# A change to a kernel

A Trainium2 kernel in raw Bass. Each change is traced through the code before it is run; then its result is given, and at the end why.

## The inputs

From the reference program:

~~~python
D_MODEL = 1024
BATCH = 1
SEQ = 256
DEPTH = 2
DEC_BATCH = 8
DEC_SEQ = 8
PAST_LEN = 2048
PAGE_SIZE = 128
A_HEADS = 8
A_HEAD_DIM = 64
A_WIDTH = A_HEADS * A_HEAD_DIM
DECAY_LORA = 64
AAA_LORA = 64
GATE_LORA = 128
A_PROJ = 3 * A_WIDTH + DECAY_LORA + AAA_LORA + GATE_LORA
B_BLOCKS = 8
B_WIDTH = 512
B_BLOCK = B_WIDTH // B_BLOCKS
CONV_W = 4
LRU_C = 8.0
C_HEADS = 4
C_KDIM = 128
C_VDIM = 128
C_KWIDTH = C_HEADS * C_KDIM
C_WIDTH = C_HEADS * C_VDIM
CHUNK = 64
N_IN = A_PROJ + 2 * B_WIDTH + 2 * C_KWIDTH + 2 * C_WIDTH + 3 * D_MODEL
D_FF = 2816
RMS_EPS = 1e-6
GN_EPS = 64e-5
kernel_name = 'hybrid_rwkv7_rglru_hgrn2_decode_step'
~~~

The reference program's inputs, by name, type and shape:

~~~text
x_prompt: float32 [1, 256, 1024]
x_sample: float32 [8, 8, 1024]
state_rwkv: float32 [2, 8, 8, 64, 64]
state_shift: float32 [2, 8, 1792]
state_lru: float32 [2, 8, 512]
state_conv: float32 [2, 8, 3, 512]
state_hgrn: float32 [2, 8, 4, 128, 128]
ffn1_pre_g: float32 [2, 1024]
ffn1_post_g: float32 [2, 1024]
ffn1_wg: float32 [2, 1024, 2816]
ffn1_wu: float32 [2, 1024, 2816]
ffn1_wd: float32 [2, 2816, 1024]
mix_pre_g: float32 [2, 1024]
mix_post_g: float32 [2, 1024]
w_in: float32 [2, 1024, 7936]
rwkv_mu: float32 [2, 1792]
rwkv_w0: float32 [2, 512]
rwkv_w2: float32 [2, 64, 512]
rwkv_a0: float32 [2, 512]
rwkv_a2: float32 [2, 64, 512]
rwkv_g2: float32 [2, 128, 512]
rwkv_k_k: float32 [2, 512]
rwkv_k_a: float32 [2, 512]
rwkv_r_k: float32 [2, 8, 64]
rwkv_ln_g: float32 [2, 512]
rwkv_ln_b: float32 [2, 512]
lru_conv_w: float32 [2, 4, 512]
lru_conv_b: float32 [2, 512]
lru_wa: float32 [2, 8, 64, 64]
lru_ba: float32 [2, 512]
lru_wx: float32 [2, 8, 64, 64]
lru_bx: float32 [2, 512]
lru_lam: float32 [2, 512]
hgrn_lb_logits: float32 [2, 512]
hgrn_norm_g: float32 [2, 512]
proj_a: float32 [2, 512, 1024]
proj_b: float32 [2, 512, 1024]
proj_c: float32 [2, 512, 1024]
w_out: float32 [2, 1024, 1024]
ffn2_pre_g: float32 [2, 1024]
ffn2_post_g: float32 [2, 1024]
ffn2_wg: float32 [2, 1024, 2816]
ffn2_wu: float32 [2, 1024, 2816]
ffn2_wd: float32 [2, 2816, 1024]
~~~

## The kernel

This version passes the check below. Parts that the changes do not touch are left out, as marked.

~~~python
from contextlib import ExitStack
import numpy as np
import concourse.bass as bass
from concourse import mybir
F32 = mybir.dt.float32
F32R = mybir.dt.float32r
U32 = mybir.dt.uint32
ALU = mybir.AluOpType
ACT = mybir.ActivationFunctionType
AX = mybir.AxisListType
P = 128
D = 1024
KD = D // P
L = 2
TP = 256
NB = 8
# ... lines 17 to 23 left out
BLK = 2048
# ... lines 25 to 27 left out
B_F1, B_A, B_B, B_C, B_G0, B_G1, B_PROJ, B_OUT, B_F2, NBLK = 0, 34, 42, 46, 54, 58, 66, 72, 76, 110
# ... lines 29 to 37 left out
NTURN = 2 * (B_G0 - B_B)
NLOAD = (NBLK - (B_G0 - B_B)) // 2
# ... lines 40 to 94 left out
def trunk(nc, xT, wstream, smallw, params, logits, consts, st_shift, st_rwkv, st_lru, st_conv, st_hgrn,
          yT, o_shift, o_rwkv, o_lru, o_conv, o_hgrn):
    ctx = ExitStack()
    with ctx:
# ... lines 99 to 107 left out
        split_store = nc.dram_tensor("split_store", (L * NTURN, P, 1024), F32).ap()
# ... lines 109 to 119 left out
        u, ulo = shared("u", KD, T, views=[("ulo", (KD * T,))])
# ... lines 121 to 144 left out
        gchunk = sb("gchunk", NCH - 1)
        gstream = sb("gstream", NB)
        ss2, wss = shared("ss2", 2, NB, CH, views=[("wss", (1024,))])
        ss, ssn = ss2[:, 0], ss2[:, 1]
        hs2, wha = shared("hs2", 2, NB, P, views=[("wha", (BLK,))])
        hs, hsn = hs2[:, 0], hs2[:, 1]
        shift_in = sb("shift_in", 14, NB)
        shift_out = sb("shift_out", 14, NB + 1)
        lru_in = sb("lru_in", 4, NB)
        lru_out = sb("lru_out", 4, NB + 1)
        conv_in = sb("conv_in", 4, NB, 3)
        conv_out = sb("conv_out", 4, NB + 1, 3)
        spc = sb("spc", 6, 4)
        ov, hfh, hfl, *whi, ovr = shared("ov", 64, T, views=[("hfh", (KF, T)), ("hfl", (KF, T)), ("whi0", (BLK,)), ("whi1", (BLK,))],
                                         whole=[("ovr", (64, T))])
        gs, h32 = ov[:, 60:62, :], ov[:, 62:64, :]
        gate, pbc, oa, lo = ov[:, 0:24, :], ov[:, 24:48, :], ov[:, 48:52, :], ov[:, 52:64, :]
        ob, oc = pbc[:, 0:4, :], pbc[:, 8:12, :]
        pa = gate[:, 0:14, :]
        logd, cum, cumm, kk0, kp, bb, gam, igam, gamm = (gate[:, 14 + i, :] for i in range(9))
        gate_in = gate[:, 23, :]
        xs, dd = pair[:, 0:3, :], pair[:, 3:6, :]
        kksq, rkr, nrm = (dd[:, i, :] for i in range(3))
        sqf = sq[:, :, :].rearrange("p a t -> p (a t)")
        hof = ho[:, :, :].rearrange("p a t -> p (a t)")
        def chunks(v):
            return v.rearrange("p (c s) -> p c s", c=NCH)
        abq = sqf.rearrange("p (c k s) -> p c k s", c=NCH, k=4)
        ao = [chunks(hof[:, 640 * i:640 * (i + 1)]) for i in range(2)]
        tinv, tinvt = chunks(hof[:, 1280:1920]), chunks(hof[:, 1920:2560])
        y_, ysq = (zs[:, :, :].rearrange("p c s -> p (c s)")[:, i * T:(i + 1) * T] for i in range(2))
        dev, sd = (ktok[:, :, :].rearrange("p c s -> p (c s)")[:, i * T:(i + 1) * T] for i in range(2))
        rsd = btok[:, :, :].rearrange("p c s -> p (c s)")[:, 0:T]
        def streams(v):
            return v.rearrange("p (b v) -> p b v", b=NB)
        ub = streams(zs[:, :, :].rearrange("p c s -> p (c s)")[:, 0:512])
        vb, tmpb = streams(hof[:, 0:512]), streams(hof[:, 640:1152])
        hq, hf, hk = xs[:, 0, :], xs[:, 1, :], xs[:, 2, :]
        pre, suf, gzs = dd[:, 0, :], dd[:, 1, :], dd[:, 2, :]
        qp, ks, att, sgq, sgf, sgz, osb, osq = (ho[:, i, :] for i in range(8))
        qps = qp, zs[:, :, :].rearrange("p c s -> p (c s)")[:, T:2 * T]
        kss = ks, ktok[:, :, :].rearrange("p c s -> p (c s)")[:, T:2 * T]
        vt3 = sqf[:, 0:384].rearrange("p (c v) -> p c v", c=3)
        kt3 = sqf[:, 384:768].rearrange("p (c v) -> p c v", c=3)
        hvb = streams(sqf[:, 768:1792])
        hst = sqf[:, 1792:2048].rearrange("p (b v) -> p b v", b=2)
        hv = ktok[:, :, :].rearrange("p c s -> p (c s)")[:, 0:T]
        hrt = zs[:, :, :].rearrange("p c s -> p (c s)")[:, 0:T]
        hrs = btok[:, :, :].rearrange("p c s -> p (c s)")[:, 0:T]
        XPW = 3 + TP + NB * (3 + TS)
        xp = pair[:, :, :].rearrange("p a t -> p (a t)")[:, 0:4 * XPW].rearrange("p (k n) -> p k n", k=4)
        xc, lr, li, la = gate[:, 8:12, :], sq[:, 4:8, :], ho[:, 0:4, :], ho[:, 4:8, :]
        lth, lb_, lge = lo[:, 0:4, :], lo[:, 4:8, :], lo[:, 8:12, :]
        merged = pbc[:, 12:20, :]
        wpc, wlt = (ovr[:, a:b, :].rearrange("p a t -> p (a t)") for a, b in ((24, 48), (60, 64)))
        branch_hi = [ovr[:, 52:56, :], ovr[:, 56:60, :], uh[:, 0:4, :]]
        branch_lo = [ovr[:, 48:52, :], ovr[:, 24:28, :], ovr[:, 32:36, :]]
        merged_hi, merged_lo = ovr[:, 24:32, :], ovr[:, 36:44, :]
        rooms = {"WA0": wha[:, 0:1024], "WA1": wha[:, 1024:2048], "WB0": whb[:, 0:1024], "WB1": whb[:, 1024:2048],
                 "U0": ulo[:, 0:1024], "U1": ulo[:, 1024:2048], "LO": wlt[:, 0:1024], "SS": wss[:, :],
                 "H0": whi[0][:, 0:1024], "H1": whi[0][:, 1024:2048]}
# ... lines 206 to 212 stand in the diff
            if h < H_A:
                return raw[j % 2][:, 0:KD * P].rearrange("p (k n) -> p k n", k=KD)
            if H_PROJ <= h < H_OUT:
                return raw[j % 2][:, :].rearrange("p (k n) -> p k n", k=4)[:, :, 256 * c:256 * c + 256]
            return raw[j % 2][:, :].rearrange("p (k n) -> p k n", k=KD)[:, :, P * c:P * c + P]
        def split_half(h):
            return [rooms[r].rearrange("p (k n) -> p k n", k=4 if H_PROJ <= h < H_OUT else KD) for r in HOMES[h]]
        dps = ctx.enter_context(nc.psum_tensor("dps", [P, 4, 512], F32))
        mx = ctx.enter_context(nc.psum_tensor("mx", [P, 4, 512], F32))
        mx01 = mx[:, 0:2, :].rearrange("p b n -> p (b n)")
        mx23 = mx[:, 2:4, :].rearrange("p b n -> p (b n)")
        names = """ones_loaded const_loaded lg_loaded prm_loaded prm_ready sw_loaded shift_loaded lru_loaded ss_loaded hs_loaded
        block_done full_done half_done half_hi half_lo branch_hi branch_lo merged_hi merged_lo x_new x_first uh_first u_first sq_ready sq_added sq_last first_done hi_ready lo_ready uh_ready sum_done rt_ready u_ready u_half u_full nh_ready nl_ready x_spilled x_back turn_done turn_hi presplit silu_ready h_ready
        lgexp_in lgexp_out zero_ready pa_ready lora_in_ready lora_act_ready lora_done lora_ready
        kk0_ready kksq_ready kn_done norm_ready rkr_ready rk_done rkv_ready cumm_ready gam_ready ve_ready
        e_ready abq_done abq_ready tok_done tok_ready ao_ready z_done z_ready tinv_done tinvt_done tinv_ready tinvt_ready
        p_done pn_ready u_done uc_ready s_done s_ready y_done ye_ready sp_done spn_ready sy_done su_done
        suc_ready sst_done ye4_ready yt_done yt_ready mean_done dev_ready devsq_ready var_done sd_ready oa_ready
        ss_stored ssn_ready shift_stored shift_out_ready
        xc_ready gelu_ready lg_done lgate_ready spln_ready lam_ready a_ready b2_ready bs_ready ob_ready
        lru_out_ready lru_stored
        hsig_ready hq_ready att_done qk_ready ht_done ht_ready hkt_ready hst1_done hst1_ready
        hb_ready hst_done o_done osq_ready om_done osd_ready oc_ready hs_stored hsn_ready
        merged_ready y_stored lru_free ss_free hs_free""".split()
        S = {n: sem(n) for n in names}
        x_loaded = [sem(f"x_loaded{j}") for j in range(4)]
        w_loaded = [sem("w_loaded0"), sem("w_loaded1")]
        pre_loaded, pre_hi, pre_lo, pre_stored, turn_loaded, low_loaded = (
            [sem(f"{n}{h}") for h in range(2)]
            for n in ("pre_loaded", "pre_hi", "pre_lo", "pre_stored", "turn_loaded", "low_loaded"))
        pair_free = [sem("pair_free0"), sem("pair_free1")]
        def pcol(name, i, n=1):
            a = PCOL[name]
            return prm[:, a + i:a + i + n] if isinstance(i, int) else prm[:, bass.ds(i + a, n)]
        def gain(l, name, i):
            a = PCOL[name] + i
            return prm_all[:, l, a:a + 1]
        def next_norm(l, f):
            if f == 0:
                return l, 1, "mix_pre_g"
            return (l + 1, 0, "ffn1_pre_g") if l < L - 1 else None
        def tiles_at(t, i, n):
            return t[:, i:i + n, :] if isinstance(i, int) else t[:, bass.ds(i, n), :]
        def tile_at(t, i):
            return t[:, i, :] if isinstance(i, int) else t[:, bass.ds(i, 1), :].rearrange("p a t -> p (a t)")
        def wait_block(eng, l, f, j):
            eng.wait_ge(S["block_done"], l * NFF + (j + (B_A * f + 3)))
        def wait_half(eng, l, h):
            eng.wait_ge(S["half_done"], l * NHALF + (h + 1))
        def wait_full(eng, l, j):
            eng.wait_ge(S["full_done"], l * (B_PROJ - B_G0) + (j - B_G0 + 1))
        def wait_turn(eng, l, g):
            eng.wait_ge(S["turn_done"], l * NTURN + (g + 1))
        def landed(l, pair):
            return (l * NLOAD + pair - ((B_G0 - B_B) // 2 if 2 * pair >= B_G0 else 0)) * 16 + 16
        block = ctx.enter_context(nc.Block())
        def product_at(li, c, n=1):
            if li == 1:
                return mx01[:, c * P:(c + n) * P]
            return mx[:, 1, c * P:(c + n) * P] if c < NCH - 1 else mx[:, 3, 0:P]
        @block.sync
        def _(sp):
            sp.dma_start(cst[:, 0:2 * P], consts[:, 0:2 * P]).then_inc(S["ones_loaded"], 16)
            for j in range(4):
                sp.dma_start(x[:, 2 * j:2 * j + 2, :], xT[:, 2 * j:2 * j + 2, :]).then_inc(x_loaded[j], 16)
            def load(l, i, b, s):
                sp.dma_start(raw[s][:, :], wstream[bass.ds(l * NBLK + i * 2 + (b + s), 1), :, :]
                             .rearrange("a p n -> (a p) n")).then_inc(w_loaded[s], 16)
            def raw_free(l, j):
                if j < B_A + 2:
                    sp.wait_ge(S["lo_ready"], l * NFF + (j + 1))
                elif j < B_B + 2 or j >= B_PROJ + 2:
                    sp.wait_ge(S["half_lo"], l * NHALF + (last_half(j - 2) + 1))
                else:
                    wait_full(sp, l, j - 2)
            for l in range(L):
                if l == 0:
                    for s in range(2):
                        load(0, 0, 0, s)
                    sp.dma_start(cst[:, 2 * P:NCONST], consts[:, 2 * P:NCONST]).then_inc(S["const_loaded"], 16)
                with sp.Fori(1 - l, B_A // 2) as i:
                    for s in range(2):
                        sp.wait_ge(S["lo_ready"], l * NFF + i * 2 + (s + 1))
                        load(l, i, 0, s)
                order = mixer_order()
                for j in range(B_A, B_B):
                    s = j % 2
                    raw_free(l, j)
                    load(l, 0, order[j - B_A] - s, s)
                    if j == B_A + 3:
                        sp.wait_ge(S["x_new"], l * 12 + 8)
                        sp.dma_start(yT, x[:, :, :]).then_inc(S["x_spilled"], 16)
                for g in range(NTURN):
                    if g < 2:
                        raw_free(l, B_B + g)
                    else:
                        wait_turn(sp, l, g - 2)
                    sp.dma_start(raw[g % 2][:, 0:1024],
                                 wstream[l * NBLK + order[B_B - B_A + g // 2], :, 1024 * (g % 2):1024 * (g % 2) + 1024])\
                        .then_inc(turn_loaded[g % 2], 16)
                    sp.wait_ge(S["presplit"], l * NTURN + g + 1)
                    sp.dma_start(parts[g % 2][:, 1024:2048].bitcast(F32), split_store[l * NTURN + g, :, :])\
                        .then_inc(low_loaded[g % 2], 16)
                for j in range(B_G0, B_F2 + 2):
                    if j < B_G0 + 2:
                        wait_turn(sp, l, NTURN - 2 + j - B_G0)
                    else:
                        raw_free(l, j)
                    load(l, 0, j - j % 2, j % 2)
                    if j == B_G0 + 1:
                        sp.wait_ge(S["x_spilled"], l * 16 + 16)
                        sp.dma_start(x[:, :, :], yT).then_inc(S["x_back"], 16)
                with sp.Fori(0, B_A // 2 - 1) as i:
                    for s in range(2):
                        sp.wait_ge(S["lo_ready"], l * NFF + i * 2 + (B_A + 2 + s + 1))
                        load(l, i, B_F2 + 2, s)
            for j in range(4):
                sp.wait_ge(S["x_new"], 3 * L * 4 + j + 1)
                sp.dma_start(yT[:, 2 * j:2 * j + 2, :], x[:, 2 * j:2 * j + 2, :]).then_inc(S["y_stored"], 16)
            sp.wait_ge(S["y_stored"], 64)
        @block.gpsimd
        def _(pool):
            pool.dma_start(prm_all[:, :, :], params.rearrange("l p n -> p l n")).then_inc(S["prm_loaded"], 16)
            pool.dma_start(lg[:, :, :], logits).then_inc(S["lg_loaded"], 16)
            nc.gpsimd.memset(E[:, :, :, :], 0.0).then_inc(S["zero_ready"], 1)
            nc.gpsimd.memset(YE[:, :, :], 0.0).then_inc(S["zero_ready"], 1)
            for free in ("lru_free", "ss_free", "hs_free"):
                pool.sem_inc(S[free], 1)
            def lay(t, l):
                return t[bass.ds(l, 1)]
            for l in range(L):
                pool.wait_ge(S["sum_done"], l * 6 + 1)
                pool.dma_start(sw[:, :, :], lay(smallw, l).rearrange("a p k n -> (a p) k n"))\
                    .then_inc(S["sw_loaded"], 16)
                pool.dma_start(shift_in[:, :, :], lay(st_shift, l).rearrange("a p k n -> (a p) k n"))\
                    .then_inc(S["shift_loaded"], 16)
                pool.dma_start(lru_in[:, :, :], lay(st_lru, l).rearrange("a p k n -> (a p) k n"))\
                    .then_inc(S["lru_loaded"], 16)
                pool.dma_start(conv_in[:, :, :, :].rearrange("p k b n -> p k (b n)"),
                               lay(st_conv, l).rearrange("a p k n -> (a p) k n")).then_inc(S["lru_loaded"], 16)
                order = mixer_order()[B_B - B_A:]
                for q in range(len(order) + 1):
                    for h in range(2):
# ... lines 356 to 369 stand in the diff
                                      pa[:, :, TP:T].rearrange("p k (b n) -> p k b n", b=NB)[:, :, :, TS - 1])\
                    .then_inc(S["shift_out_ready"], 1)
                pool.wait_ge(S["shift_out_ready"], l + 1)
                pool.dma_start(lay(o_shift, l).rearrange("a p k n -> (a p) k n"), shift_out[:, :, :])\
                    .then_inc(S["shift_stored"], 16)
                pool.wait_ge(S["shift_stored"], l * 16 + 16)
                for p in range(HP):
                    n = l * HP + p
                    pool.wait_ge(S["oa_ready"], n + 1)
                    pool.dma_start(ss[:, :, :], st_rwkv[bass.ds(n, 1)].rearrange("a p b v -> (a p) b v"))\
                        .then_inc(S["ss_loaded"], 16)
                    pool.wait_ge(S["ssn_ready"], n + 1)
                    pool.dma_start(o_rwkv[bass.ds(n, 1), :, 0:1, :].rearrange("a p b v -> (a p) (b v)"), st[:, 4, :])\
                        .then_inc(S["ss_stored"], 16)
                    pool.dma_start(o_rwkv[bass.ds(n, 1), :, 1:NB + 1, :].rearrange("a p b v -> (a p) b v"),
                                   ssn[:, :, :]).then_inc(S["ss_stored"], 16)
                    pool.wait_ge(S["ss_stored"], n * 32 + 32)
                    pool.sem_inc(S["ss_free"], 1)
                pool.wait_ge(S["lru_out_ready"], l + 1)
                pool.dma_start(lay(o_lru, l).rearrange("a p k n -> (a p) k n"), lru_out[:, :, :])\
                    .then_inc(S["lru_stored"], 16)
                pool.dma_start(lay(o_conv, l).rearrange("a p k n -> (a p) k n"),
                               conv_out[:, :, :, :].rearrange("p k b n -> p k (b n)")).then_inc(S["lru_stored"], 16)
                pool.wait_ge(S["lru_stored"], l * 32 + 32)
                pool.sem_inc(S["lru_free"], 1)
                for p in range(4):
                    n = l * 4 + p
                    pool.wait_ge(S["oc_ready"], n + 1)
                    pool.dma_start(hs[:, :, :], st_hgrn[bass.ds(n, 1)].rearrange("a p b v -> (a p) b v"))\
                        .then_inc(S["hs_loaded"], 16)
                    pool.wait_ge(S["hsn_ready"], n + 1)
                    pool.dma_start(o_hgrn[bass.ds(n, 1), :, 0:1, :].rearrange("a p b v -> (a p) (b v)"), hst[:, 1, :])\
                        .then_inc(S["hs_stored"], 16)
                    pool.dma_start(o_hgrn[bass.ds(n, 1), :, 1:NB + 1, :].rearrange("a p b v -> (a p) b v"),
                                   hsn[:, :, :]).then_inc(S["hs_stored"], 16)
                    pool.wait_ge(S["hs_stored"], n * 32 + 32)
                    pool.sem_inc(S["hs_free"], 1)
            pool.wait_ge(S["shift_stored"], 16 * L)
            pool.wait_ge(S["lru_stored"], 32 * L)
            pool.wait_ge(S["ss_stored"], 32 * HP * L)
            pool.wait_ge(S["hs_stored"], 32 * 4 * L)
        @block.tensor
        def _(pe):
            pe.sem_inc(S["block_done"], 2)
            pe.wait_ge(S["ones_loaded"], 16)
            def block_in(l, half, s):
                pe.wait_ge(w_loaded[s], landed(l, half))
            def pair_wait(l, qhalf, s):
                pe.wait_ge(pair_free[s], l * (NPAIR // 2) + qhalf + 1)
            def product(out, h, k, n0, src, first, last):
                wh, wl = split_half(h)
                hi, lo_ = src
                for i, (w, v) in enumerate(((wh, hi), (wh, lo_), (wl, hi))):
                    m = pe.matmul(out, w[:, k, n0:n0 + P], v[:, k, :], start=first and i == 0,
                                  stop=last and i == 2, skip_group_check=True)
                return m
            def low_rank_tiles(l):
                for h in range(H_A):
                    pe.wait_ge(S["half_lo"], l * NHALF + (h + 1))
                for k in range(2):
                    u_wait(l, 1, k)
# ... lines 431 to 468 left out
            def turn_pieces(l, p):
                done = [0]
                def some(n):
                    for i in range(done[0], done[0] + n):
# ... lines 473 to 476 left out
                        if i % 8 == 0:
                            pe.wait_ge(S["turn_hi"], l * NTURN + g + 1)
                            pe.wait_ge(low_loaded[g % 2], (l * (NTURN // 2) + g // 2) * 16 + 16)
# ... lines 480 to 515 left out
            def split_tiles(s, kt, hi, lo_, half, first=True, last=True, k0=0, norm=None, ends=None):
                wh, wl = (v[s][:, 0:kt * 256].rearrange("p (k n) -> p k n", k=kt) for v in (whi, wlo))
                order = [(c, k, 0) for c in range(2) for k in range(kt)]
                if norm:
                    order = [(c, k, 0) for k in range(2) for c in range(2)]
                    order += [(c, k, j) for j in range(1, 4) for c in range(2) for k in (2 * j, 2 * j + 1)]
                for c, k, j in order:
# ... lines 523 to 830 left out
                        pair_wait(l, (Q_OUT + j - B_OUT) // 2, j % 2)
                    for k in range(KD):
                        if h == NHALF - 1 and k == 0:
                            added_sum(l, 3)
                        elif h == NHALF - 1 and k == KD - 1:
                            next_sum(l, 3)
                        m = product(dps[:, 2 * (j % 2) + c, 0:T], h, k, 0, (merged_hi, merged_lo), k == 0, k == KD - 1)
                    m.then_inc(S["half_done"], 1)
                post_sum(l, 3)
                ffn(l, B_F2, Q_F2, 1)
        @block.scalar
        def _(act):
            def fn(out, in_, f, **kw):
                return nc.scalar.activation(out, in_, f, **kw)
            act.wait_ge(S["zero_ready"], 4)
            def root(l, idx):
                act.wait_ge(S["sum_done"], l * 6 + (idx + 1))
                fn(rt[:, :], mx[:, 3, 0:T], ACT.Sqrt, scale=1.0 / D, bias=epst[:, 0:1]).then_inc(S["rt_ready"], 1)
            def high_input(l, name, j, ready=None):
                m = fn(uh[:, 2 * j, :], x[:, 2 * j, :], ACT.Copy, scale=gain(l, name, 2 * j))
                if j == 0:
                    m.then_inc(S["uh_first"], 1)
                if ready:
                    act.wait_ge(S["x_new"], ready)
                fn(uh[:, 2 * j + 1, :], x[:, 2 * j + 1, :], ACT.Copy, scale=gain(l, name, 2 * j + 1))\
                    .then_inc(S["uh_ready"], 1)
            def square(j):
                fn(u[:, 2 * j:2 * j + 2, :], x[:, 2 * j:2 * j + 2, :], ACT.Square).then_inc(S["sq_ready"], 1)
            def enter(l, n, name):
                act.wait_ge(S["x_first"], l * 3 + n)
                high_input(l, name, 0, l * 12 + (4 * n + 1))
                square(0)
                for j in range(1, 4):
                    act.wait_ge(S["x_new"], l * 12 + (4 * n + j + 1))
                    high_input(l, name, j)
                    square(j)
            def read_squared(l, s, k, name):
                src = dps[:, 2 * s:2 * s + 2, 0:T]
                fn(sq[:, k:k + 2, :], src, ACT.Square).then_inc(S["sq_ready"], 1)
                fn(ho[:, k, :], src[:, 0, :], ACT.Copy, scale=gain(l, name, k))
                fn(ho[:, k + 1, :], src[:, 1, :], ACT.Copy, scale=gain(l, name, k + 1)).then_inc(pair_free[s], 1)
            def read_last(l, c, name):
                src, k = dps[:, 2 + c, 0:T], KD - 2 + c
                fn(sq[:, k, :], src, ACT.Square).then_inc(S["sq_last" if c else "sq_ready"], 1)
                m = fn(ho[:, k, :], src, ACT.Copy, scale=gain(l, name, k))
                if c:
                    m.then_inc(pair_free[1], 1)
            def sqrt_table():
                fn(epst[:, 2:3], epst[:, 0:1], ACT.Sqrt)
            def split_hi(l, i, j, s, f):
                act.wait_ge(w_loaded[s], i * 16 + landed(l, ((B_F1, B_F2)[f] + j) // 2))
                wait_block(act, l, f, i * 2 + (j - 2))
                fn(whi[s][:, :], raw[s][:, :], ACT.Copy).then_inc(S["hi_ready"], 1)
            def read_pair(l, j, s, dst, f, n=2):
                if j < B_B:
                    wait_half(act, l, last_half(j))
                elif j < B_G0:
                    wait_turn(act, l, 2 * (j - B_B) + 1)
                else:
                    wait_full(act, l, j)
                return fn(dst, dps[:, 2 * s:2 * s + n, 0:T], f)
# ... lines 892 to 897 stand in the diff
                post = ("ffn1_post_g", "ffn2_post_g")[f]
                with act.Fori(0, KF // 2) as i:
                    split_hi(l, i, 2, 0, f)
                    act.wait_ge(pair_free[0], l * (NPAIR // 2) + i + (q // 2 + 2))
                    fn(gs[:, :, :], gs[:, :, :], ACT.Silu).then_inc(S["silu_ready"], 1)
                    if f == 0:
                        presplit_hi(l, i)
                    split_hi(l, i, 3, 1, f)
                sqrt_table()
                for j in range(11):
                    if j % 3 == 2:
                        wait_block(act, l, f, KF + j)
                        read_squared(l, j // 3 % 2, j // 3 * 2, post)
                    if j < 10:
                        split_hi(l, 0, KF + j + 2, j % 2, f)
                    if f == 0 and j == 1:
                        presplit_hi(l, KF // 2)
                if f == 0:
                    high(l, 0)
                    high(l, 1)
                elif l < L - 1:
                    split_hi(l + 1, 0, 0, 0, 0)
                act.wait_ge(S["first_done"], l * 2 + f + 1)
                read_last(l, 0, post)
                wait_block(act, l, f, KF + 11)
                read_last(l, 1, post)
                root(l, 4 * f + 1)
                if f == 0:
                    high(l, 2)
                elif l < L - 1:
                    split_hi(l + 1, 0, 1, 1, 0)
                if next_norm(l, f):
                    enter(*next_norm(l, f))
                    if f == 0:
                        high(l, 3)
                    root(next_norm(l, f)[0], 2 * next_norm(l, f)[1])
            def high(l, h):
                j, c = half_block(h)
                if c == 0:
                    act.wait_ge(w_loaded[j % 2], landed(l, j // 2))
                if h == 0:
                    act.wait_ge(S["presplit"], l * NTURN + NTURN)
                elif h == 1:
                    wait_block(act, l, 0, B_A - 2)
                elif h == 2:
                    wait_block(act, l, 0, B_A - 1)
                elif h == H_PROJ:
                    act.wait_ge(S["lg_done"], l * 2 + 2)
                elif h == H_PROJ + 2:
                    act.wait_ge(S["hs_free"], l * 4 + 5)
                if 4 <= h < H_PROJ or h >= H_PROJ + 4:
                    wait_half(act, l, max(h - 4, 1))
                fn(split_half(h)[0], full_half(h), ACT.Copy).then_inc(S["half_hi"], 1)
            def key_square(n):
                act.wait_ge(S["kk0_ready"], n + 1)
                fn(kksq, kk0, ACT.Square).then_inc(S["kksq_ready"], 1)
            def key_norm(n):
                act.wait_ge(S["kn_done"], n + 1)
                fn(nrm, mx[:, 3, 0:T], ACT.Sqrt).then_inc(S["norm_ready"], 1)
            def decays(n):
                act.wait_ge(S["cumm_ready"], n + 1)
                fn(gam, cum, ACT.Exp)
                fn(igam, cum, ACT.Exp, scale=-1.0)
                fn(gamm, cumm, ACT.Exp).then_inc(S["gam_ready"], 1)
                for h in range(2):
                    r = slice(CH * h, CH * h + CH)
                    m = fn(E[r, 4, :, r], chunks(xs[r, 2, :]), ACT.Copy)
                m.then_inc(S["ve_ready"], 1)
            def read_turn(l, p, i):
                j, t = B_B + 3 * p + i, 8 + 4 * p + 2 * i if i < 2 else 2 * p
                read_pair(l, j, j % 2, pbc[:, t:t + 2, :], ACT.Copy).then_inc(pair_free[j % 2], 1)
            def turn_high(l, g):
                act.wait_ge(turn_loaded[g % 2], (l * (NTURN // 2) + g // 2) * 16 + 16)
                fn(parts[g % 2][:, 0:1024], raw[g % 2][:, 0:1024], ACT.Copy).then_inc(S["turn_hi"], 1)
            def rwkv_pair(l, p, more):
                n = l * HP + p
                act.wait_ge(S["tok_done"], n * 3 + 1)
                fn(btok[:, :, :], chunks(mx23[:, 0:640]), ACT.Copy).then_inc(S["tok_ready"], 1)
                act.wait_ge(S["tok_done"], n * 3 + 2)
                fn(ktok[:, :, :], chunks(mx01[:, 0:640]), ACT.Copy).then_inc(S["tok_ready"], 1)
                act.wait_ge(S["tok_done"], n * 3 + 3)
                fn(vtok[:, :, :], chunks(mx[:, 2, 0:T]), ACT.Copy).then_inc(S["tok_ready"], 1)
                if p:
                    turn_high(l, 6 * p + 1)
                for li in range(1, 6):
                    nch = NCH if li <= 2 else NCH - 1
                    act.wait_ge(S["z_done"], n * 6 + (li + 1))
                    fn(zs[:, 0:nch, :], mx01[:, 0:nch * P].rearrange("p (c s) -> p c s", c=nch), ACT.Copy)\
                        .then_inc(S["z_ready"], 1)
                    if li == 4:
                        read_turn(l, p, 0)
                    if li == 3:
                        if more:
                            key_square(n + 1)
                        turn_high(l, 6 * p + 2)
                    if li == 4 and more:
                        key_norm(n + 1)
                if more:
                    decays(n + 1)
                turn_high(l, 6 * p + 3)
                turn_high(l, 6 * p + 4)
                read_turn(l, p, 1)
                turn_high(l, 6 * p + 5)
                act.wait_ge(S["yt_done"], n + 1)
                fn(y_, mx[:, 3, 0:T], ACT.Copy).then_inc(S["yt_ready"], 1)
                act.wait_ge(S["dev_ready"], n + 1)
                fn(ysq, dev, ACT.Square).then_inc(S["devsq_ready"], 1)
# ... lines 1005 to 1155 left out
        def _(dve):
            def tt(out, a, b, op):
                return nc.vector.tensor_tensor(out, a, b, op)
# ... lines 1159 to 1178 left out
            tt(lgt[:, 2, :], lg[:, 0, :], lg[:, 1, :], ALU.max)
            fence()
            for i in range(L):
                m = tt(lgt[:, i, :], lg[:, i, :], lgt[:, 2, :], ALU.subtract)
            m.then_inc(S["lgexp_in"], 1)
            def lower_bounds():
                dve.wait_ge(S["lgexp_out"], 1)
                tt(lgt[:, 0, :], lgt[:, 2, :], lgt[:, 3, :], ALU.add)
# ... lines 1187 to 1194 left out
            def low_half(l, h):
                hi, lo_ = split_half(h)
                dve.wait_ge(S["half_hi"], l * NHALF + (h + 1))
                if h == 4:
                    dve.wait_ge(S["ss_free"], l * HP + 1)
                elif h == H_PROJ + 1:
                    dve.wait_ge(S["ss_free"], (l + 1) * HP + 1)
                elif h == H_PROJ + 2:
                    wait_full(dve, l, B_PROJ - 1)
                tt(lo_, full_half(h), hi.bitcast(F32), ALU.subtract).then_inc(S["half_lo"], 1)
            def scale(l, idx):
                dve.wait_ge(S["rt_ready"], l * 6 + (idx + 1))
                nc.vector.reciprocal(rs[:, :], rt[:, :])
                fence()
            def times_scale(out, in_):
                return mul(out, in_, rs[:, :].unsqueeze(1).to_broadcast([P, 2, T]))
            def low_input(l, n, name, j, rest=None):
                def low(k):
                    return stt(ul[:, k, :], x[:, k, :], gain(l, name, k), uh[:, k, :].bitcast(F32), ALU.mult, ALU.subtract)
                if j == 0:
                    dve.wait_ge(S["uh_first"], l * 3 + (n + 1))
                    low(0).then_inc(S["u_first"], 1)
                    if rest:
                        rest()
                    dve.wait_ge(S["uh_ready"], l * 12 + (4 * n + 1))
                else:
                    dve.wait_ge(S["uh_ready"], l * 12 + (4 * n + j + 1))
                    low(2 * j)
                low(2 * j + 1).then_inc(S["u_ready"], 1)
            def add_squares(l, idx, j):
                dve.wait_ge(S["sq_ready"], l * 24 + (4 * idx + j + 1))
                m = tt(sq[:, 2 * j, :], sq[:, 2 * j, :], sq[:, 2 * j + 1, :], ALU.add)
                if j:
                    fence()
                    m = tt(sq[:, 0, :], sq[:, 0, :], sq[:, 2 * j, :], ALU.add)
                if j == 2:
                    m.then_inc(S["sq_added"], 1)
            def border(l, idx, step, following):
                def scaled(j):
                    k = slice(2 * j, 2 * j + 2)
                    times_scale(ho[:, k, :], ho[:, k, :])
                    fence()
                def renew(k):
                    return stt(x[:, k, :], ho[:, k, :], step, x[:, k, :], ALU.mult, ALU.add)
                scale(l, idx)
                for k in range(2):
                    mul(ho[:, k, :], ho[:, k, :], rs[:, :])
                    fence()
                    renew(k).then_inc(S["x_new" if k else "x_first"], 1)
                for j in range(4):
                    if j == 0 and following:
                        low_input(*following, j, lambda: scaled(1))
                    else:
                        if j < 3:
                            scaled(j + 1)
                        if following:
                            low_input(*following, j)
                    if j < 3:
                        renew(slice(2 * j + 2, 2 * j + 4)).then_inc(S["x_new"], 1)
            def split_lo(l, f, i, j, s):
                dve.wait_ge(S["hi_ready"], l * NFF + i * 2 + (B_A * f + j + 1))
                tt(wlo[s][:, :], raw[s][:, :], whi[s][:, :].bitcast(F32), ALU.subtract).then_inc(S["lo_ready"], 1)
# ... lines 1257 to 1263 stand in the diff
                scale(l, 4 * f)
                with dve.Fori(0, KF // 2) as i:
                    wait_block(dve, l, f, i * 2)
                    times_scale(gs[:, :, :], dps[:, 0:2, 0:T]).then_inc(pair_free[0], 1)
                    split_lo(l, f, i, 2, 0)
                    if f == 0:
                        presplit_lo(l, i)
                    dve.wait_ge(S["silu_ready"], l * 22 + i + (11 * f + 1))
                    wait_block(dve, l, f, i * 2 + 1)
                    mul(h32, dps[:, 2:4, 0:T], gs[:, :, :]).then_inc(pair_free[1], 1)
                    fence()
                    times_scale(h32, h32)
                    fence()
                    nc.vector.tensor_copy(tiles_at(hfh, i * 2, 2), h32)
                    fence()
                    tt(tiles_at(hfl, i * 2, 2), h32, tiles_at(hfh, i * 2, 2).bitcast(F32), ALU.subtract)
                    dve.drain().then_inc(S["h_ready"], 1)
                    split_lo(l, f, i, 3, 1)
                if l == f == 0:
                    lower_bounds()
                for j in range(2, 12):
                    split_lo(l, f, 0, KF + j, j % 2)
                    if f == 0 and j == 3:
                        presplit_lo(l, KF // 2)
                    if j in (4, 7, 10):
                        add_squares(l, 4 * f + 1, j // 3 - 1)
                if f == 0:
                    low_half(l, 0)
                    low_half(l, 1)
                elif l < L - 1:
                    split_lo(l + 1, 0, 0, 0, 0)
                border(l, 4 * f + 1, 0.5, next_norm(l, f))
            def token_shift(l, src, k0, nk, strided, parts=(0, 1)):
                mu0 = PCOL["rwkv_mu"]
                if strided is None:
                    s, sh, mu = src[:, k0:k0 + nk, :], shift_in[:, k0:k0 + nk, :], prm[:, mu0 + k0:mu0 + k0 + nk]
                else:
                    s = src[:, 0:12, :].rearrange("p (i j) t -> p i j t", i=3)[:, :, bass.ds(strided, 1), :]\
                        .rearrange("p i j t -> p i (j t)")
                    sh = shift_in[:, 0:12, :].rearrange("p (i j) t -> p i j t", i=3)[:, :, bass.ds(strided, 1), :]\
                        .rearrange("p i j t -> p i (j t)")
                    mu = prm[:, mu0:mu0 + 12].rearrange("p (i j) -> p i j", i=3)[:, :, bass.ds(strided, 1)]\
                        .rearrange("p i j -> p (i j)")
                d = dd[:, 0:nk, :]
                ds_, sd_ = (v[:, :, TP:T].rearrange("p i (b t) -> p i b t", b=NB) for v in (d, s))
                if 0 in parts:
                    tt(d[:, :, 1:TP], s[:, :, 0:TP - 1], s[:, :, 1:TP], ALU.subtract)
                    ts(d[:, :, 0:1], s[:, :, 0:1], -1.0, ALU.mult)
                    for i in range(nk):
                        tt(ds_[:, i, :, 1:TS], sd_[:, i, :, 0:TS - 1], sd_[:, i, :, 1:TS], ALU.subtract)
                        tt(ds_[:, i, :, 0], sh[:, i, :], sd_[:, i, :, 0], ALU.subtract)
                    fence()
                if 1 not in parts:
                    return None
                mul(d, d, mu.unsqueeze(2).to_broadcast([P, nk, T]))
                fence()
                return tt(xs[:, 0:nk, :], d, s, ALU.add)
            def half(kind, h, a, b):
                r = slice(CH * h, CH * h + CH)
                return mul(E[r, kind, :, r], chunks(a[r, :]), chunks(b[r, :]))
            r_, k_, v_ = (xs[:, i, :] for i in range(3))
            def prepare(l, p, step):
# ... lines 1326 to 1333 left out
                elif step == 2:
                    ts(logd, tile_at(lo, p), -EM05, ALU.mult)
                    ts(bb, a_, 1.0, ALU.subtract, pcol("rwkv_k_a", p), ALU.mult)
# ... lines 1337 to 1340 left out
                elif step == 3:
                    tt(cumm, cum, logd, ALU.subtract).then_inc(S["cumm_ready"], 1)
# ... lines 1343 to 1364 left out
            def rwkv_pair(l, p, more):
# ... lines 1366 to 1378 left out
                tt(tinvt, identb, ao[0], ALU.subtract)
                level_part(1).then_inc(S["ao_ready"], 1)
                dve.wait_ge(S["z_done"], n * 6 + 1)
                tt(tinv, identb, chunks(mx01[:, 0:640]), ALU.subtract).then_inc(S["tinv_ready"], 1)
                if more:
                    prepare(l, p + 1, 0)
                for li in range(1, 6):
# ... lines 1386 to 1404 left out
                    if nt:
                        dve.wait_ge(S["tinv_done"], n * 4 + li)
                        tt(tinv[:, 0:nt, :], tinv[:, 0:nt, :], chunks_of(mx23[:, 0:nt * P]), ALU.subtract)\
# ... lines 1408 to 1410 left out
                    m = tt(tinvt[:, 0:first, :], tinvt[:, 0:first, :], chunks_of(product_at(li, 0, first)), ALU.subtract)
                    if first < nch:
                        m = tt(tinvt[:, first, :], tinvt[:, first, :], product_at(li, first), ALU.subtract)
                    m.then_inc(S["tinvt_ready"], 1)
                dve.wait_ge(S["ss_free"], n + 1)
# ... lines 1416 to 1448 left out
                stt(pn[:, :], mx[:, 1, 0:CH], -1.0, ps1[:, :], ALU.mult, ALU.subtract).then_inc(S["spn_ready"], 1)
# ... lines 1450 to 1460 left out
                for h in range(2):
                    r = slice(CH * h, CH * h + CH)
                    m = tt(YE[r, NCH - 1, r], mx[r, 3, 0:CH], ps1[r, :], ALU.add)
                m.then_inc(S["ye4_ready"], 1)
                dve.wait_ge(S["sst_done"], n + 1)
                tt(ssn[:, :, :], ss[:, :, :], streams(mx[:, 0, :]), ALU.add)
# ... lines 1467 to 1486 left out
                tt(dev, dev, tile_at(oa, p), ALU.add)
# ... lines 1488 to 1516 left out
            def rglru(l):
                dve.wait_ge(S["lru_free"], l + 1)
# ... lines 1519 to 1535 left out
                tt(lbs, lbs, h0, ALU.add)
# ... lines 1537 to 1550 left out
            def low_branch(l, br):
                src = (oa, ob, oc)[br]
                dve.wait_ge(S["branch_hi"], l * 3 + (br + 1))
                tt(branch_lo[br], src[:, :, :], branch_hi[br].bitcast(F32), ALU.subtract).then_inc(S["branch_lo"], 1)
            def hgrn_head(l, p):
# ... lines 1556 to 1599 left out
                dve.wait_ge(S["hs_free"], n + 1)
# ... lines 1601 to 1612 left out
                tt(hsn[:, :, :], hsn[:, :, :], streams(mx01), ALU.add).then_inc(S["hsn_ready"], 1)
# ... lines 1614 to 1622 left out
            for l in range(L):
# ... lines 1624 to 1654 left out
                tt(spc[:, 3, :], spc[:, 3, :], spc[:, 2, :], ALU.add)
# ... lines 1656 to 1664 left out
                def low_normed(a, b):
                    dve.wait_ge(S["nh_ready"], l * 2 + 1 + a // 4)
                    for k in range(a, b):
                        m = tt(nl[k], u[:, k, :], nh[:, k, :].bitcast(F32), ALU.subtract)
# ... lines 1669 to 1703 left out
                def low_merged(i):
                    k = slice(2 * i, 2 * i + 2)
                    dve.wait_ge(S["merged_hi"], l * 4 + (i + 1))
                    tt(merged_lo[:, k, :], merged[:, k, :], merged_hi[:, k, :].bitcast(F32), ALU.subtract)\
# ... lines 1708 to 1710 left out
                for h in range(H_PROJ, H_OUT):
# ... lines 1712 to 1717 left out
                    if br:
                        fence()
                        m = tt(merged[:, k, :], merged[:, k, :], xs[:, 0:2, :], ALU.add)
# ... lines 1721 to 1764 left out
def kernel(**inputs):
# ... lines 1766 to 1784 left out
    arrays = {"wstream": np.stack(blocks)}
# ... lines 1786 to 1824 left out
~~~

## The check

Each version is built for the chip and then run in the instruction-level simulator with its race detector on. The run must end, and the outputs must be finite and agree with the reference within bounds. A version can fail by a data race, a semaphore race, a deadlock, NaN or inf, wrong values, a read of memory that it has not written, or a refusal by the build. The simulator fills memory that was never written with NaN and refuses most reads of bytes that still belong to an earlier tile.

## Change 1, to the kernel above

~~~diff
--- before.py
+++ after.py
@@ -206,7 +206,7 @@
         for i in range(6):
             rooms[f"P{i}"] = wpc[:, 1024 * i:1024 * i + 1024]
         uflat = u[:, :, :].rearrange("p a t -> p (a t)")
-        pre_raw, pre_low, pre_high = ([v[:, 1024 * h:1024 * h + 1024] for h in range(2)] for v in (uflat, ulo, wha))
+        pre_raw, pre_high = ([v[:, 1024 * h:1024 * h + 1024] for h in range(2)] for v in (uflat, wha))
         nl = [wha[:, T * k:T * k + T] for k in range(6)] + [ovr[:, 0, :], ovr[:, 4, :]]
         def full_half(h):
             j, c = half_block(h)
@@ -356,14 +356,15 @@
                         g = l * NTURN + 2 * (q - 1) + h
                         if q:
                             pool.wait_ge(pre_lo[h], l * len(order) + q)
-                            pool.dma_start(split_store[g, :, :], pre_low[h].bitcast(F32)).then_inc(pre_stored[h], 16)
+                        if q < len(order):
+                            pool.dma_start(pre_raw[h], wstream[l * NBLK + order[q], :, 1024 * h:1024 * h + 1024])\
+                                .then_inc(pre_loaded[h], 16)
+                        if q:
+                            pool.dma_start(split_store[g, :, :], pre_high[h].bitcast(F32)).then_inc(pre_stored[h], 16)
                     for h in range(2):
                         if q:
                             pool.wait_ge(pre_stored[h], (l * len(order) + q) * 16)
                             pool.sem_inc(S["presplit"], 1)
-                        if q < len(order):
-                            pool.dma_start(pre_raw[h], wstream[l * NBLK + order[q], :, 1024 * h:1024 * h + 1024])\
-                                .then_inc(pre_loaded[h], 16)
                 pool.wait_ge(S["pa_ready"], l + 1)
                 nc.gpsimd.tensor_copy(shift_out[:, :, 0:1], pa[:, :, TP - 1:TP])
                 nc.gpsimd.tensor_copy(shift_out[:, :, 1:NB + 1],
@@ -892,6 +893,7 @@
             def presplit_hi(l, i):
                 for h in range(2):
                     act.wait_ge(pre_loaded[h], l * (NTURN * 8) + 16 + i * 16)
+                    act.wait_ge(S["presplit"], l * NTURN + h + i * 2)
                     fn(pre_high[h], pre_raw[h], ACT.Copy).then_inc(pre_hi[h], 1)
             def ffn(l, b, f):
                 q = (Q_F1, Q_F2)[f]
@@ -1257,7 +1259,7 @@
             def presplit_lo(l, i):
                 for h in range(2):
                     dve.wait_ge(pre_hi[h], l * (NTURN // 2) + 1 + i)
-                    tt(pre_low[h], pre_raw[h], pre_high[h].bitcast(F32), ALU.subtract).then_inc(pre_lo[h], 1)
+                    tt(pre_high[h], pre_raw[h], pre_high[h].bitcast(F32), ALU.subtract).then_inc(pre_lo[h], 1)
             def ffn(l, b, f):
                 q = (Q_F1, Q_F2)[f]
                 split_lo(l, f, 0, 1, 1)
~~~

### Trace

1. The diff, hunk by hunk.
   - Hunk 1: `pre_low` (the `ulo` view) is dropped. `pre_raw` stays on `uflat` and `pre_high` on `wha`, 1024 columns per half.
   - Hunk 2, Pool: after the wait on `pre_lo[h]`, the next raw half is loaded first, then `pre_high[h]` is stored to `split_store`. The waits on `pre_stored[h]` and the increments of `presplit` stay in the second `h` loop.
   - Hunk 3, ScalarE `presplit_hi`: adds `act.wait_ge(S["presplit"], l * NTURN + h + i * 2)`.
   - Hunk 4, VectorE `presplit_lo`: writes the low part in place over `pre_high[h]`.

2. Constants. `NTURN = 2 * (54 - 42)` = 24. Trips: `Fori(0, KF // 2)` plus `presplit_hi(l, KF // 2)`. The wait constant `l * (NTURN * 8)` = 192 per layer is 12 rounds of 16, so there are 12 rounds, i = 0 to 11, and `len(order)` = 12. The Pool increments `presplit` twice in each of q = 1..12, so 24 per layer, which agrees with `high`'s wait for `l * NTURN + NTURN` and the sync wait for `l * NTURN + g + 1`.

3. Can the earlier load overwrite a raw half still being read? Load q of half h follows `pre_lo[h] >= l*12 + q`. That value comes from the VectorE subtraction reading `pre_raw[h]`, which itself follows `pre_hi[h]`, incremented by the ScalarE copy reading the same half. Both readers have completed. Load q-1 has also reached its full count by then, so `pre_loaded[h]` never has two loads in flight. Closed.

4. Is the in-place subtraction sound? Output and second input are the same bytes, element for element, and the ScalarE writer is waited for through `pre_hi[h]`. All operands are in SBUF. The store reads after `pre_lo[h]`, and its `.bitcast(F32)` matches the DRAM dtype. Nothing goes wrong within one round.

5. Is the next ScalarE write of `pre_high[h]` held until the store has read it? For trip i it must follow the store of round q = i, half h. In layer 0 the Pool's increments of round q bring `presplit` to 2q-1 for h = 0 and 2q for h = 1. The values needed would be 2i-1 and 2i. The added waits ask for 2i (h = 0) and 2i+1 (h = 1). For h = 0 this is the completion of both stores of round i, so it covers the hazard. For h = 1 it is one increment beyond round i, belonging to round q = i+1. Can that one arrive?

6. First trip by hand, l = 0.
   - Pool, q = 0: the first loop issues raw loads for h = 0 and h = 1. The second loop does nothing, as `if q:` is false. `presplit` = 0.
   - ScalarE, i = 0, h = 0: `pre_loaded[0] >= 16` is met, `presplit >= 0` is met, and the copy takes `pre_hi[0]` to 1.
   - ScalarE, i = 0, h = 1: `pre_loaded[1] >= 16` is met, then it waits for `presplit >= 0 + 1 + 0` = 1.
   - VectorE, i = 0, h = 0: subtracts, `pre_lo[0]` = 1. At h = 1 it waits for `pre_hi[1] >= 1`.
   - Pool, q = 1, first loop, h = 0: `pre_lo[0] >= 1` is met, raw 0 is reloaded and `pre_high[0]` stored. At h = 1 it waits for `pre_lo[1] >= 1`.
   - The first `pool.sem_inc(S["presplit"], 1)` lies in the second `h` loop, behind that wait.

7. The cycle: ScalarE needs `presplit` = 1 from the Pool, the Pool needs `pre_lo[1]` from VectorE, and VectorE needs `pre_hi[1]` from the ScalarE instruction stuck behind its wait. Could another increment break it? The printed starting increments go only to `lru_free`, `ss_free` and `hs_free`. An extra start value of `presplit` would also shift the sync engine's waits for `g + 1`, which match the Pool's count exactly. The printed code offers no other source.

8. Other trips share the shape: i = 5 would want 11 for h = 1 while round 5 ends at 10; i = 11 wants 23 while round 11 ends at 22. In layer 1 the base is 24 and the first trip's h = 1 wants 25. None of these would be reached.

9. Weighing: reload order, in-place subtraction and store reads are ordered. The wait on half 1 asks for an increment that depends on its own copy. This holds on every schedule, at the first trip of layer 0's first FFN, before any output. The forecast is a hang of ScalarE, VectorE and Pool, with the other engines stopping behind them.

Verdict before the run: it deadlocks (chance of passing: 3 in 100).

### Result

The version deadlocked.

~~~text
DeadlockException: Deadlock detected!
simulate(): machine quiescent with 7 timeline(s) still parked — deadlock:
  Core 0: DVE waits for ACT, ACT waits for PL, PL waits for DVE.
  The program has branches, so an instruction said to be still to come may never run.
  Core 0: DVE is stuck at I-11220 (TensorTensor, kernel.py:1160): pre_hi1 (Sem245) is 0 and must be >= 1. ACT I-9807 (Activation, kernel.py:845) would add 1, but ACT is stuck at it; 3 more instructions would add to it.
  Core 0: ACT is stuck at I-9807 (Activation, kernel.py:845): presplit (Sem141) is 0 and must be >= 1. PL I-532 (EventSemaphore, just before kernel.py:360) would add 1, but comes 2 instructions after I-529, where PL is stuck; 47 more instructions would add to it.
  Core 0: PL is stuck at I-529 (DMACopy, kernel.py:360): pre_lo1 (Sem247) is 0 and must be >= 1. DVE I-11220 (TensorTensor, kernel.py:1160) would add 1, but DVE is stuck at it; 3 more instructions would add to it.
  Core 0: SP is stuck at I-14340 (FusedRegOps, just before kernel.py:279): lo_ready (Sem128) is 5 and must be >= 6. DVE I-11214 (TensorTensor, kernel.py:1160) adds 1 on each pass of its loop, and DVE is stuck in that loop at I-11220; 53 more instructions would add to it.
  Core 0: PE is stuck at I-1091 (EventSemaphore, just before kernel.py:531): lo_ready (Sem128) is 5 and must be >= 6. DVE I-11214 (TensorTensor, kernel.py:1160) adds 1 on each pass of its loop, and DVE is stuck in that loop at I-11220; 53 more instructions would add to it.
~~~

## Trying a fix

Steps 5 to 7 found this: `presplit (Sem141)` at 0 with 1 needed is ScalarE's half-1 wait, held behind `pre_lo1` and `pre_hi1`. The `h +` term set it off. Trip i needs both stores of round i, hence 2i for either half, without a negative first count.

~~~diff
--- before.py
+++ after.py
@@ -894,5 +894,5 @@
                 for h in range(2):
                     act.wait_ge(pre_loaded[h], l * (NTURN * 8) + 16 + i * 16)
-                    act.wait_ge(S["presplit"], l * NTURN + h + i * 2)
+                    act.wait_ge(S["presplit"], l * NTURN + i * 2)
                     fn(pre_high[h], pre_raw[h], ACT.Copy).then_inc(pre_hi[h], 1)
             def ffn(l, b, f):
~~~

Round i brings `presplit` to l * NTURN + 2i, and it depends only on trip i - 1, so both copies of trip i can proceed once both stores have read `pre_high`. Round i + 1 increments only after both copies, so the count stays unambiguous. The last stores finish before `high(l, 0)` through its existing wait. The remaining risk is a conflict over `wha` or `u` in left-out lines, which the deadlock could have hidden; it weighs little. Chance of passing: 91 in 100.

The patched version passed the check.

The run confirms that the ring of waits is gone and that the simulator finds no second fault behind it; the patched version was not run on a chip. The patch cures the fault and keeps the early reload, the in-place subtraction and the added wait. Half 0 strictly needs only 2i - 1, so its wait is one increment stricter than its own store requires, as the change already had it. The second wait of each trip repeats the first.

## Why change 1 failed

A wait may ask only for increments that can be made without the work it holds back. Before the change the Pool reloaded `pre_raw[h]` after its `pre_stored[h]` wait, so ScalarE's `pre_loaded[h]` wait alone covered the earlier store. The rule is the code's own semaphore count. A chip would hang too (not run): the Trainium skill's page on debugging hangs lists an unsatisfiable set of semaphore waits as a cause.

The trace in hindsight. The forecast was right, and by the true cause; steps 6 and 7 decided it. One statement in step 7 is false: "The printed starting increments go only to `lru_free`, `ss_free` and `hs_free`". The tensor block also prints `pe.sem_inc(S["block_done"], 2)`; it does not touch `presplit`, so the conclusion stands. Recounted, 12 rounds, 24 increments per layer, 11 against 10 at i = 5, and 23 against 22 at i = 11 all hold. The early reload and the in-place subtraction of steps 3 and 4 remain unchanged in the patched version, which passed; that supports their closure in the simulator.

To carry over. When a wait is added so that a buffer can be reused, run its first trip for each part of the buffer and check that the increment it asks for does not depend on the work that the wait holds back; here adding `h` to the threshold asked for one increment from the round still to come.
